# A change to a kernel

A Trainium2 kernel in Tile for eight cores. Each change is traced through the code before it is run; then its result is given, and at the end why.

## The inputs

From the reference program:

~~~python
D_MODEL = 2048
BATCH = 1
SEQ = 512
DEPTH = 1
GRID_W = 64
PLE_DIM = 256
HG_HEADS = 8
HG_DK = 128
HG_DV = 128
HG_W = HG_HEADS * HG_DK
HG_CHUNK = 64
NA_HEADS = 8
NA_HD = 128
NA_W = NA_HEADS * NA_HD
NA_KH = 8
NA_KW = 16
N_IN = 5 * HG_W + 4 * NA_W + 2 * D_MODEL
EPS = 1e-6
NEG = -1e30
F_MIN = 1e-6
kernel_name = "hybrid_hgrn2_natten_gated_encoder"
_SPLITS = [HG_W, 2 * HG_W, 3 * HG_W, 4 * HG_W, 5 * HG_W,
           5 * HG_W + NA_W, 5 * HG_W + 2 * NA_W, 5 * HG_W + 3 * NA_W,
           5 * HG_W + 4 * NA_W, 5 * HG_W + 4 * NA_W + D_MODEL]
_drawn_inputs = setup_float32
def setup_float32(seed: int = 0) -> dict:
    key = jax.random.key(0)
    ks = jax.random.split(key, 16)
    n = jax.random.normal
    f32 = jnp.float32
    return {
        "x": n(ks[0], (BATCH, SEQ, D_MODEL), f32),
        "p": n(ks[1], (DEPTH, BATCH, SEQ, PLE_DIM), f32),
        "norm_g": 1.0 + 0.02 * n(ks[2], (DEPTH, D_MODEL), f32),
        "w_in": n(ks[3], (DEPTH, D_MODEL, N_IN), f32) * D_MODEL ** -0.5,
        "hgrn_lb": n(ks[4], (DEPTH, 2, HG_W), f32),
        "hgrn_onorm": 1.0 + 0.02 * n(ks[5], (DEPTH, HG_DV), f32),
        "na_qnorm": 1.0 + 0.02 * n(ks[6], (DEPTH, NA_HD), f32),
        "na_knorm": 1.0 + 0.02 * n(ks[7], (DEPTH, NA_HD), f32),
        "na_rpb": 0.02 * n(ks[8], (DEPTH, NA_HEADS, 2 * NA_KH - 1, 2 * NA_KW - 1), f32),
        "w_branch_a": n(ks[9], (DEPTH, HG_W, D_MODEL), f32) * HG_W ** -0.5,
        "w_branch_b": n(ks[10], (DEPTH, NA_W, D_MODEL), f32) * NA_W ** -0.5,
        "w_out": n(ks[11], (DEPTH, D_MODEL, D_MODEL), f32) * D_MODEL ** -0.5,
        "ple_norm": 1.0 + 0.02 * n(ks[12], (DEPTH, D_MODEL), f32),
        "w_ple_gate": n(ks[13], (DEPTH, D_MODEL, D_MODEL), f32) * D_MODEL ** -0.5,
        "w_ple": n(ks[14], (DEPTH, PLE_DIM, D_MODEL), f32) * PLE_DIM ** -0.5,
    }
def setup_float32(seed=0):
    import zlib
    import numpy as np
    out = dict(_drawn_inputs(seed))
    spreads = {}
    factors = {'norm_g': 6.518,
     'hgrn_onorm': 24.705,
     'na_qnorm': 8.0,
     'na_knorm': 8.0,
     'na_rpb': 100.382,
     'ple_norm': 200.0,
     'w_ple_gate': 31.584,
     'p': 6.245,
     'w_ple': 6.248}
    for name, (base, spread) in spreads.items():
        noise = np.random.default_rng([zlib.crc32(name.encode()), seed]).standard_normal(out[name].shape)
        drawn = base * np.exp(spread * noise) if base else spread * noise
        out[name] = __import__('jax').numpy.asarray(drawn.astype(out[name].dtype))
    for name, factor in factors.items():
        out[name] = (out[name] * factor).astype(out[name].dtype)
    return out
def setup_inputs():
    return {k: jnp.asarray(v).astype(jnp.bfloat16) for k, v in setup_float32(0).items()}
~~~

## The kernel

This version passes the check below.

~~~python
import heapq
import itertools
import numpy as np
import ml_dtypes
import concourse.bass as bass
from concourse import mybir
from concourse.libnrt import PhysicalAddress
from concourse.replica_groups import get_dma_mask_from_physical, logical_to_physical_core_id
BF = mybir.dt.bfloat16
FH = mybir.dt.float16
F32 = mybir.dt.float32
U8 = mybir.dt.uint8
AF = mybir.ActivationFunctionType
ALU = mybir.AluOpType
AX = mybir.AxisListType
ET = mybir.EngineType
ORDERED = {ET.PE, ET.Activation, ET.Pool, ET.SP, ET.DVE}
EPS = 1e-6
FMIN = 1e-6
NEG = -1e30
ALL8 = ("core_a", "core_b", "hbm")
PSCALE = 64.0
SSCALE = 2.0 ** -16
MC = 6
def input_shard_spec():
    return {
        "na_rpb": (None, ALL8, None, None),
        "w_branch_a": (None, None, ALL8),
        "w_branch_b": (None, None, ALL8),
    }
def view(t, off, dims):
    a = t[:]
    return bass.AP(tensor=a.tensor, offset=a.offset + off, ap=[list(a.ap[0])] + [list(d) for d in dims])
def tables():
    s = np.arange(128)
    lv = np.zeros((128, 7, 128), np.uint8)
    for i in range(7):
        m = 1 << i
        lv[:, i, :] = ((s[:, None] // (2 * m)) == (s[None, :] // (2 * m))) & ((s[:, None] // m) != (s[None, :] // m))
    cm = np.zeros((128, 3, 32, 8), np.float32)
    for n, b in enumerate((0, 1, 3)):
        for q in range(128):
            c = 16 * b + q // 8
            c0 = min(max(c - 8, 0), 48)
            for j in range(32):
                cc = 16 * b - 8 + j
                if not (c0 <= cc < c0 + 16):
                    cm[q, n, j, :] = NEG
    return lv, cm.reshape(128, 768).astype(ml_dtypes.bfloat16)
def kernel(tc, ins, outs):
    nc = tc.nc
    out = outs[0]
    lvn, cmn = tables()
    lv_d = nc.inline_tensor(lvn.reshape(128, 896), name="lvmask")
    cm_d = nc.inline_tensor(cmn, name="colmask")
    w_in = ins["w_in"]
    with (
        tc.sbuf_pool(name="c", bufs=1) as cp,
        tc.sbuf_pool(name="wp", bufs=4) as wp,
        tc.sbuf_pool(name="wk", bufs=2) as wk,
        tc.psum_pool(name="mm", bufs=3) as pmm,
        tc.psum_pool(name="lv", bufs=2) as plv,
        tc.psum_pool(name="ax", bufs=3) as pax,
        tc.tile_pool(name="dr", bufs=1, space=bass.MemoryType.DRAM) as dr,
    ):
        OU = [cp.tile([128, 2, 8, 128], BF, name=f"OU{b}") for b in range(4)]
        SQ = [cp.tile([128, 8, 4], FH, name=f"SQ{h}") for h in range(2)]
        early = tc.sbuf_pool(name="early", bufs=1)
        ep = early.__enter__()
        with tc.manual_schedule(engines=ORDERED):
            prm = cp.tile([16, 128], BF, name="prm")
            prn = cp.tile([128, 5], BF, name="prn")
            nc.gpsimd.dma_start(out=prm[:], in_=ins["norm_g"][0].rearrange("(k p) -> k p", p=128))
            idb = cp.tile([16, 16], BF, name="idb")
            idh = cp.tile([128, 128], FH, name="idh")
            def identity(t, n):
                nc.gpsimd.memset(t[:], 0.0)
                nc.gpsimd.affine_select(out=t[:], in_=t[:], compare_op=ALU.not_equal, fill=1.0, base=0, pattern=[[-1, n]], channel_multiplier=1)
            identity(idb, 16)
            xT = ep.tile([128, 16, 512], BF, name="xT")
            def load_x(c):
                nc.sync.dma_start_transpose(out=xT[:, 2 * c:2 * c + 2, :], in_=ins["x"][0, :, c * 256:(c + 1) * 256])
            load_x(0)
            load_x(1)
            nc.scalar.preload_act_table_set("natural_log_exp_and_others")
            pid_of = {e: e.partition_id() for e in (nc.scalar, nc.gpsimd)}
            wma = wp.tile([128, 16, 256], BF, name="w_m0", tag="wm", bufs=3)
            wv = wp.tile([128, 16, 256], BF, name="wv", tag="wm", bufs=3)
            wmb = wp.tile([128, 16, 256], BF, name="w_m1", tag="wm", bufs=3)
            def load_m(eng, i, k0, k1):
                src = w_in[0, k0 * 128:k1 * 128, bass.ds(pid_of[eng] * 256 + 9216 + 2048 * i, 256)]
                eng.dma_start(out=(wma, wmb)[i][:, k0:k1, :], in_=src.rearrange("(k p) c -> p k c", p=128))
            load_m(nc.scalar, 0, 0, 2)
            load_m(nc.scalar, 0, 2, 4)
            load_m(nc.scalar, 0, 4, 6)
            load_m(nc.scalar, 0, 6, 8)
            load_x(2)
            pid = pid_of[nc.sync] = nc.sync.partition_id()
            def wcol(base, width=128):
                return w_in[0, :, bass.ds(pid * width + base, width)].rearrange("(k p) c -> p k c", p=128)
            wt = {nm: wp.tile([128, 16, 128], BF, name="w_" + nm, tag="w") for nm in ("hf", "hb")}
            def load_wk(nm, base, k0, k1):
                nc.sync.dma_start(out=wt[nm][:, k0:k1, :], in_=wcol(base)[:, k0:k1, :])
            for c in range(3, 8):
                load_x(c)
                if c > 3:
                    load_m(nc.sync, 0, 2 * c, 2 * c + 2)
                load_wk("hf", 2048, 2 * c - 6, 2 * c - 4)
            load_wk("hf", 2048, 10, 16)
            load_wk("hb", 3072, 0, 8)
            load_wk("hb", 3072, 8, 16)
            nhalf = cp.tile([128, 4], F32, name="nhalf")
            rp = cp.tile([1, 512], BF, name="rp")
            load_m(nc.gpsimd, 1, 0, 2)
            nc.gpsimd.memset(nhalf[:], -0.5)
            nc.gpsimd.memset(rp[:], 0.0)
            load_m(nc.gpsimd, 1, 2, 4)
            pace = ep.tile([1, 8], BF, name="pace")
            small = [
                (prn[:, 0:2], ins["ple_norm"][0].rearrange("(j c) -> c j", j=2)[bass.ds(pid_of[nc.gpsimd] * 128, 128), :]),
                (prn[:, 2:3], ins["hgrn_onorm"][0:1, :].rearrange("a c -> c a")),
                (prn[:, 3:4], ins["na_qnorm"][0:1, :].rearrange("a c -> c a")),
                (prn[:, 4:5], ins["na_knorm"][0:1, :].rearrange("a c -> c a")),
                (rp[0:1, 16:481], ins["na_rpb"][0].rearrange("h a b -> h (a b)")),
            ]
            for c in range(2, 8):
                nc.gpsimd.tensor_copy(pace[0:1, c:c + 1], xT[0:1, 2 * c - 2, 0:1])
                load_m(nc.gpsimd, 1, 2 * c, 2 * c + 2)
                if small:
                    dst, src = small.pop(0)
                    nc.gpsimd.dma_start(out=dst, in_=src)
            def load_w(nm, base):
                wt[nm] = wp.tile([128, 16, 128], BF, name="w_" + nm, tag="w")
                nc.sync.dma_start(out=wt[nm][:], in_=wcol(base))
            rpd = dr.tile([1, 512], BF, name="rpd")
            rr_ = wk.tile([1, 512], BF, name="rr_", tag="sq")
            nc.gpsimd.memset(rr_[:], 0.0)
            nc.gpsimd.tensor_copy(view(rr_, 16, [[31, 15], [1, 31]]), view(rp, 46, [[31, 15], [-1, 31]]))
            nc.sync.dma_start(out=rpd[:], in_=rr_[:])
            lvm = cp.tile([128, 7, 128], U8, name="lvm")
            cmk = cp.tile([128, 3, 32, 8], BF, name="cmk")
            load_w("hq", 0)
            load_w("nq", 5120)
            pT = cp.tile([128, 2, 512], BF, name="pT")
            xc = cp.tile([128, 2, 512], BF, name="xc")
            nc.sync.dma_start_transpose(out=pT[:], in_=ins["p"][0, 0])
            for j in range(2):
                nc.sync.dma_start_transpose(out=xc[:, j:j + 1, :], in_=ins["x"][0, :, bass.ds(pid * 128 + 1024 * j, 128)])
            load_w("nk", 6144)
            nc.sync.dma_start(out=wv[:, :, 0:128], in_=wcol(1024))
            nc.sync.dma_start(out=wv[:, :, 128:256], in_=wcol(7168))
            braw = cp.tile([128, 8, 32], BF, name="braw")
            ra = rpd[:]
            for r_ in range(8):
                nc.sync.dma_start(
                    out=braw[7 - r_:128:8, :, :],
                    in_=bass.AP(tensor=ra.tensor, offset=ra.offset + 8 + 31 * r_, ap=[[1, 16], [31, 8], [1, 32]]))
            identity(idh, 128)
            ones = cp.tile([128, 128], BF, name="ones")
            nc.gpsimd.memset(ones[:], 1.0)
            mean = cp.tile([128, 128], BF, name="mean")
            nc.gpsimd.memset(mean[:], 1.0 / 2048)
            epsb = cp.tile([128, 1], F32, name="epsb")
            nc.gpsimd.memset(epsb[:], EPS)
            qn = cp.tile([128, 512], FH, name="qn")
            kn = cp.tile([128, 640], FH, name="kn")
            nc.gpsimd.memset(kn[:, 0:64], 0.0)
            nc.gpsimd.memset(kn[:, 576:640], 0.0)
            vsh = cp.tile([128, 5, 128], FH, name="vsh")
            nc.gpsimd.memset(vsh[0:64, 0, :], 0.0)
            nc.gpsimd.memset(vsh[64:128, 4, :], 0.0)
            nc.gpsimd.dma_start(out=lvm[:].rearrange("p a b -> p (a b)"), in_=lv_d[:])
            nc.gpsimd.dma_start(out=cmk[:].rearrange("p a b c -> p (a b c)"), in_=cm_d[:])
            prt = cp.tile([128, 21], F32, name="prt")
            pg = cp.tile([128, 3], F32, name="pg")
            hT = [cp.tile([128, 512], FH, name=f"hT{k}") for k in range(16)]
            rsb = cp.tile([128, 512], FH, name="rsb")
            pp = pax.tile([128, 21], BF, name="pp", tag="ax")
            tz = pmm.tile([128, 128], BF, name="tz", tag="mm")
            ma_ps = [pmm.tile([128, 512], F32, name="ma_ps", tag="mm") for _ in range(2)]
            mb_ps = pax.tile([128, 512], F32, name="mb_ps", tag="ax")
            mc_ps = plv.tile([128, 512], F32, name="mc_ps", tag="lv")
            hf_ps = pax.tile([128, 512], F32, name="hf_ps", tag="ax")
            zz = ep.tile([128, 128], BF, name="zz")
            nc.vector.memset(zz[:], 0.0)
            Ft = cp.tile([128, 2, 512], F32, name="Ft")
            acc = ep.tile([128, 2, 512], BF, name="acc")
            def busy(n):
                for _ in range(n):
                    nc.tensor.transpose(tz[:], zz[:], zz[:])
            busy(28)
            nc.tensor.transpose(pp[:, 0:16], prm[:], idb[0:16, 0:16])
            busy(5)
            nc.vector.tensor_copy(prt[:, 0:16], pp[:, 0:16])
            sx = {}
            def add(c):
                nc.vector.tensor_tensor(out=acc[:], in0=acc[:], in1=sx[c][:], op=ALU.add)
            def behind(k):
                if k >= 2:
                    nc.tensor.matmul(mb_ps[:], wmb[:, k - 2, 0:128], hT[k - 2][:], start=k == 2, stop=k == 17)
                    if k - 2 < MC:
                        nc.tensor.matmul(mc_ps[:], wmb[:, k - 2, 128:256], hT[k - 2][:], start=k == 2, stop=k - 1 == MC)
                if k >= 6:
                    nc.tensor.matmul(hf_ps[:], wt["hf"][:, k - 6, :], hT[k - 6][:], start=k == 6, stop=False)
            for c in range(8):
                cs = slice(2 * c, 2 * c + 2)
                sx[c] = acc if c == 0 else wk.tile([128, 2, 512], BF, name="sx", tag="rstd")
                nc.scalar.activation(sx[c][:], xT[:, cs, :], AF.Square)
                for k in range(2 * c, 2 * c + 2):
                    nc.vector.tensor_scalar(out=hT[k][:], in0=xT[:, k, :], scalar1=prt[:, k:k + 1], scalar2=None, op0=ALU.mult)
                    for j in range(2):
                        nc.tensor.matmul(ma_ps[j][:], wma[:, k, j * 128:(j + 1) * 128], hT[k][:], start=k == 0, stop=k == 15)
                    behind(k)
                if c > 1:
                    add(c - 1)
            add(7)
            nc.vector.tensor_tensor(out=acc[:, 0, :], in0=acc[:, 0, :], in1=acc[:, 1, :], op=ALU.add)
            pr = pax.tile([128, 512], F32, name="pr", tag="ax")
            nc.tensor.matmul(pr[:], mean[:], acc[:, 0, :], start=True, stop=True)
            for k in (16, 17):
                behind(k)
            for k in range(12, 16):
                nc.tensor.matmul(hf_ps[:], wt["hf"][:, k, :], hT[k][:], start=False, stop=k == 15)
            lg = ep.tile([128, 512], F32, name="lg")
            nc.scalar.activation(lg[:], pr[:], AF.Ln, bias=epsb[:])
            nc.scalar.activation(rsb[:], lg[:], AF.Exp, scale=-0.5)
            nc.scalar.preload_act_table_set("sigmoid_and_others")
            early.__exit__(None, None, None)
            late = tc.sbuf_pool(name="late", bufs=1, reuse_waits="tile")
            lp = late.__enter__()
            clock = [0.0]
            pending = []
            serial = itertools.count()
            def at(delay, fn):
                heapq.heappush(pending, (clock[0] + delay, next(serial), fn))
            def tick(ns):
                clock[0] += ns
                while pending and pending[0][0] <= clock[0]:
                    heapq.heappop(pending)[2]()
            def drain():
                while pending:
                    t, _, fn = heapq.heappop(pending)
                    clock[0] = max(clock[0], t)
                    fn()
            def col_mm(w, c0=0, ks=range(16), ps=None):
                if ps is None:
                    ps = pmm.tile([128, 512], F32, name="ps", tag="mm")
                for n_, k in enumerate(ks):
                    nc.tensor.matmul(ps[:], w[:, k, c0:c0 + 128], hT[k][:], start=n_ == 0, stop=n_ == len(ks) - 1)
                    tick(263)
                return ps
            Kt = cp.tile([128, 2, 512], FH, name="Kt")
            Qt = cp.tile([128, 2, 512], FH, name="Qt")
            early_ks = (0, 1, 2, 3, 4, 5, 6, 7, 14, 15, 12, 8, 13, 9, 10, 11)
            def gate(d, z):
                z0, z = z, wk.tile([128, 512], F32, name="z", tag="rstd")
                nc.vector.tensor_tensor(out=z[:], in0=z0[:], in1=rsb[:], op=ALU.mult)
                nc.scalar.activation(Ft[:, d, :], z[:], AF.Sigmoid)
                nc.scalar.activation(Kt[:, d, :], z[:], AF.Sigmoid, scale=-1.0)
            def floor(d):
                nc.vector.tensor_scalar(out=Ft[:, d, :], in0=Ft[:, d, :], scalar1=FMIN, scalar2=None, op0=ALU.max)
            raw = list(hT)
            hS = [cp.tile([128, 512], FH, name=f"hS{n_}") for n_ in range(4)]
            for n_ in range(4):
                nc.gpsimd.tensor_tensor(out=hS[n_][:], in0=raw[early_ks[12 + n_]][:], in1=rsb[:], op=ALU.mult)
            def conv(n0, n1):
                for k in early_ks[n0:n1]:
                    nc.vector.tensor_tensor(out=hT[k][:], in0=hT[k][:], in1=rsb[:], op=ALU.mult)
            sm = [[lp.tile([128, 512], FH, name=f"sm{i}{j}") for j in range(2)] for i in range(2)]
            def gate_m(ps, dst):
                z = wk.tile([128, 512], F32, name="z", tag="rstd")
                nc.vector.tensor_tensor(out=z[:], in0=ps[:], in1=rsb[:], op=ALU.mult)
                nc.scalar.activation(dst[:], z[:], AF.Sigmoid)
            gate(0, hf_ps)
            gate_m(ma_ps[0], sm[0][0])
            floor(0)
            zb = col_mm(wt["hb"], ks=early_ks)
            conv(0, 6)
            gate_m(ma_ps[1], sm[0][1])
            conv(6, 9)
            gate(1, zb)
            conv(9, 12)
            floor(1)
            gate_m(mb_ps, sm[1][0])
            mc = lp.tile([128, 512], F32, name="mc")
            nc.vector.tensor_tensor(out=mc[:], in0=mc_ps[:], in1=rsb[:], op=ALU.mult)
            for n_ in range(4):
                hT[early_ks[12 + n_]] = hS[n_]
            ps = col_mm(wt["hq"], ks=early_ks)
            nc.gpsimd.memset(SQ[0][:], 0.0)
        OA = [cp.tile([128, 8, 256], FH, name=f"OA{h}") for h in range(2)]
        OB = [cp.tile([128, 8, 256], FH, name=f"OB{h}") for h in range(2)]
        YH = [[cp.tile([128, 8, 256], FH, name=f"YH{h}{j}") for j in range(2)] for h in range(2)]
        XH = [[cp.tile([128, 8, 256], FH, name=f"XH{h}{j}") for j in range(2)] for h in range(2)]
        bufs = OA + OB + YH[0] + YH[1] + XH[0] + XH[1] + SQ
        shared = [t[:] for t in bufs] + [t[:, :, 1:8, :] for t in OU]
        with (
            tc.collective(replica_groups=[list(range(8))], shared_outs=shared, sems=len(bufs)) as cc,
            tc.manual_schedule(engines=ORDERED),
        ):
            def gather(i, mine):
                inc = cc.remote_dma_broadcast_einops(bufs[i][:], mine[:], remote_sem=cc.sems[i], repeat="R p f -> S p R f")
                cc.wait_inc(cc.sems[i], inc, acquire=[bufs[i][:]])
            def to_first(b, split):
                dst = OU[b]
                rows = out[0, b * 128:(b + 1) * 128, :].rearrange("p (j x) -> p j x", j=2)
                got = cc.sems[(0, 1, 3, 5)[b]:]
                for arm in tc.SwitchCoreId([ET.Pool, ET.SP], n=512):
                    rank = arm.logical % 8
                    node = arm.node_id_4
                    first = logical_to_physical_core_id(arm.logical - rank, node)
                    if rank == 0:
                        cores = [logical_to_physical_core_id(arm.logical + r, node) for r in range(1, 8)]
                        inc = sum(bin(get_dma_mask_from_physical(c, first)).count("1") for c in cores)
                        for n_, js in enumerate((slice(0, 1), slice(1, 2)) if split else (slice(0, 2),)):
                            cc.wait_inc(got[n_], inc * (js.stop - js.start), acquire=[dst[:, js, 1:8, :]])
                            nc.sync.dma_start(out=rows[:, js, :], in_=dst[:, js].rearrange("p j r c -> p j (r c)"))
                    else:
                        pa = PhysicalAddress.from_phys(first, node_id=node)
                        mask = get_dma_mask_from_physical(arm.pa.phys, first)
                        for j in range(2):
                            cc.remote_dma(dst[:, j, rank, :], dst[:, j, 0, :], remote_sem=got[j if split else 0], pid=pa.pnc, routing_id=pa.rid,
                                          dma_engine_mask=mask, local_sem=cc.sems[7])
                        if b == 3:
                            cc.wait_inc(cc.sems[7], bin(mask).count("1") * 8, acquire_for_writing=[t[:, :, 0, :] for t in OU],
                                        block_collective=True)
            load_w("hg", 4096)
            kd = lp.tile([128, 512], FH, name="kd")
            Fm = {1: Ft}
            for i in range(1, 8):
                m = 1 << i
                n = 512 // m
                Fm[m] = cp.tile([128, 2, n], F32, name=f"F{m}")
                src = Fm[m // 2]
                nc.gpsimd.tensor_tensor(
                    out=Fm[m][:], in0=view(src, 0, [[2 * n, 2], [2, n]]), in1=view(src, 1, [[2 * n, 2], [2, n]]), op=ALU.mult)
                if i == 1:
                    nc.gpsimd.tensor_tensor(out=kd[:], in0=Kt[:, 0, :], in1=Kt[:, 1, :], op=ALU.add)
            bias = [cp.tile([128, 32, 8], BF, name=f"bias{i}") for i in range(3)]
            og = lp.tile([128, 512], F32, name="og")
            ea = lp.tile([128, 512], F32, name="ea")
            biq = [t[:, i * 256:(i + 1) * 256] for t in (og, ea) for i in range(2)]
            iq = cp.tile([128, 4], F32, name="iq")
            nrq = cp.tile([128, 4], F32, name="nrq")
            def add_bias(i):
                nc.gpsimd.tensor_tensor(out=bias[i][:], in0=view(braw, 31, [[-1, 32], [32, 8]]), in1=cmk[:, i, :, :], op=ALU.add)
            def scale_bias(i):
                for b in ((0,), (1, 2), (3,))[i]:
                    nc.scalar.mul(biq[b], bias[i][:].rearrange("p c r -> p (c r)"), iq[:, b:b + 1])
            load_w("ng", 8192)
            sq_ = lp.tile([128, 512], F32, name="sq_")
            nc.scalar.activation(sq_[:], ps[:], AF.Sigmoid)
            nc.scalar.preload_act_table_set("natural_log_exp_and_others")
            q0 = lp.tile([128, 512], FH, name="q0")
            nc.vector.tensor_tensor(out=q0[:], in0=ps[:], in1=sq_[:], op=ALU.mult)
            nc.vector.tensor_tensor(out=Qt[:, 1, :], in0=q0[:], in1=Ft[:, 0, :], op=ALU.mult)
            nc.vector.tensor_tensor(out=Qt[:, 0, :], in0=q0[:], in1=Ft[:, 1, :], op=ALU.mult)
            nc.vector.tensor_copy(prt[:, 16:21], prn[:])
            nc.vector.tensor_scalar(out=pg[:, 0:2], in0=prt[:, 16:18], scalar1=1.0 / PSCALE, scalar2=None, op0=ALU.mult)
            nc.vector.tensor_scalar(out=pg[:, 2:3], in0=prt[:, 19:20], scalar1=128.0 ** -0.5, scalar2=None, op0=ALU.mult)
            A = cp.tile([128, 4, 512], FH, name="A")
            def dblk():
                return view(A, 0, [[640, 4], [1, 128]])
            def diagonal():
                pd = plv.tile([128, 4, 128], F32, name="pd", tag="lv")
                for j in range(4):
                    sl = slice(j * 128, (j + 1) * 128)
                    nc.tensor.matmul(pd[:, j, :], kd[:, sl], q0[:, sl], start=True, stop=True)
                nc.vector.tensor_tensor(out=dblk(), in0=pd[:], in1=view(idh, 0, [[0, 4], [1, 128]]), op=ALU.mult)
                tick(300)
            def level(i):
                m = 1 << i
                nm_ = 512 // m
                if m <= 64:
                    pd = plv.tile([128, 4, 128], F32, name="pd", tag="lv")
                    for j in range(4):
                        for d in range(2):
                            o = m * (1 - d)
                            dims = [[2 * m, 64 // m], [1, m]]
                            nc.tensor.matmul(view(pd, 128 * j + o, dims), Kt[:, d, j * 128:(j + 1) * 128],
                                             view(Qt, 512 * (1 - d) + 128 * j + o, dims), start=True, stop=True)
                elif m == 128:
                    pd = plv.tile([128, 4, 128], F32, name="pd", tag="lv")
                    for n_, (s_, t_) in enumerate(((0, 1), (1, 0), (2, 3), (3, 2))):
                        d = 0 if s_ < t_ else 1
                        nc.tensor.matmul(pd[:, n_, :], Kt[:, d, s_ * 128:(s_ + 1) * 128],
                                         Qt[:, 1 - d, t_ * 128:(t_ + 1) * 128], start=True, stop=True)
                else:
                    for d in range(2):
                        pd = plv.tile([128, 2, 256], F32, name="pd2", tag="lv")
                        for s2 in range(2):
                            s_ = 2 * d + s2
                            t0 = 256 * (1 - d)
                            nc.tensor.matmul(pd[:, s2, :], Kt[:, d, s_ * 128:(s_ + 1) * 128],
                                             Qt[:, 1 - d, t0:t0 + 256], start=True, stop=True)
                        nc.scalar.copy(A[:, 2 * d:2 * d + 2, 256 * (1 - d):256 * (1 - d) + 256], pd[:])
                if m < 256:
                    F = Fm[m]
                    dq = [[2 * m, nm_ // 2], [1, m]]
                    db = [[2, nm_ // 2], [0, m]]
                    kf = view(Kt, 0, dq)
                    kb = view(Kt, 512 + m, dq)
                    qv = view(Qt, 0, [[512 + m, 2]] + dq)
                    nc.gpsimd.tensor_tensor(out=kf, in0=kf, in1=view(F, 1, db), op=ALU.mult)
                    nc.vector.tensor_tensor(out=qv, in0=qv, in1=view(F, nm_ + 1, [[-(nm_ + 1), 2]] + db), op=ALU.mult)
                    nc.vector.tensor_tensor(out=kb, in0=kb, in1=view(F, nm_, db), op=ALU.mult)
                if i in (2, 3, 4):
                    add_bias(i - 2)
                    at(1200, lambda: scale_bias(i - 2))
                if m <= 64:
                    nc.vector.copy_predicated(dblk(), view(lvm, 128 * i, [[0, 4], [1, 128]]), pd[:])
                elif m == 128:
                    nc.scalar.copy(view(A, 128, [[1280, 2], [384, 2], [1, 128]]),
                                   pd[:].rearrange("p (a b) t -> p a b t", a=2))
                clock[0] += 400
                if i < 8:
                    at(2000, lambda: level(i + 1))
                else:
                    at(1000, try_hg)
            st = {}
            def try_hg():
                if "V" in st:
                    hg_out()
                else:
                    at(500, try_hg)
            at(2900, diagonal)
            at(4400, lambda: level(0))
            def rstd(ps, then):
                sq = wk.tile([128, 512], BF, name="sq", tag="sq")
                nc.scalar.activation(sq[:], ps[:], AF.Square)
                def fin():
                    p2 = pax.tile([128, 512], F32, name="p2", tag="ax")
                    nc.tensor.matmul(p2[:], ones[:], sq[:], start=True, stop=True)
                    r = wk.tile([128, 512], F32, name="rstd", tag="rstd")
                    nc.scalar.activation(r[:], p2[:], AF.Ln, scale=1.0 / 128, bias=epsb[:])
                    nc.scalar.activation(r[:], r[:], AF.Exp, scale=-0.5)
                    tick(263)
                    at(1500, lambda: then(r))
                at(900, fin)
            def normed(ps, dst, gcol, then=None):
                def fin(r):
                    nc.vector.scalar_tensor_tensor(
                        out=dst.rearrange("p (c r) -> p c r", r=8), in0=ps[:].rearrange("p (r c) -> p c r", c=64), scalar=gcol,
                        in1=r[:].rearrange("p (r c) -> p c r", c=64), op0=ALU.mult, op1=ALU.mult)
                    if then:
                        at(2400, then)
                return fin
            P = cp.tile([128, 4, 256], FH, name="P")
            PT = cp.tile([128, 4, 2, 128], FH, name="PT")
            mx = cp.tile([128, 4], F32, name="mx")
            mn = cp.tile([128, 4], F32, name="mn")
            prq = cp.tile([128, 4], F32, name="prq")
            l_ = cp.tile([128, 4], F32, name="l_")
            rl = cp.tile([128, 4], F32, name="rl")
            def scores(pb):
                S = wk.tile([128, 2, 256], F32, name="S", tag="rstd")
                s_ps = pax.tile([128, 2, 256], F32, name="s_ps", tag="ax")
                for bb in range(2):
                    b = pb * 2 + bb
                    nc.tensor.matmul(s_ps[:, bb, :], qn[:, b * 128:(b + 1) * 128], kn[:, b * 128:b * 128 + 256], start=True, stop=True)
                tick(264)
                for bb in range(2):
                    b = pb * 2 + bb
                    nc.vector.tensor_tensor_reduce(
                        out=S[:, bb, :], in0=s_ps[:, bb, :], in1=biq[b],
                        scale=-1.0, scalar=3e38, op0=ALU.add, op1=ALU.min, accum_out=mx[:, b:b + 1])
                nc.vector.tensor_tensor(out=mn[:, 2 * pb:2 * pb + 2], in0=mx[:, 2 * pb:2 * pb + 2], in1=prq[:, 2 * pb:2 * pb + 2], op=ALU.mult)
                for bb in range(2):
                    b = pb * 2 + bb
                    nc.scalar.activation(P[:, b, :], S[:, bb, :], AF.Exp, scale=nrq[:, b:b + 1], bias=mn[:, b:b + 1], accum_out=l_[:, b:b + 1])
                at(4500 if pb else 2000, lambda: soft(pb))
                if pb == 0:
                    at(1500, lambda: scores(1))
            def soft(pb):
                nc.vector.reciprocal(rl[:, 2 * pb:2 * pb + 2], l_[:, 2 * pb:2 * pb + 2])
                for bb in range(2):
                    b = pb * 2 + bb
                    (nc.vector if pb else nc.gpsimd).tensor_scalar(out=P[:, b, :], in0=P[:, b, :], scalar1=rl[:, b:b + 1], scalar2=None, op0=ALU.mult)
                at(1500 if pb else 4400, lambda: p_t(pb))
            def p_t(pb):
                pt = pax.tile([128, 2, 2, 128], FH, name="pt", tag="ax")
                for bb in range(2):
                    for h in range(2):
                        nc.tensor.transpose(pt[:, bb, h, :], P[:, pb * 2 + bb, h * 128:(h + 1) * 128], idh[:])
                nc.scalar.copy(PT[:, 2 * pb:2 * pb + 2], pt[:])
                tick(264)
            def query(ps):
                sq = wk.tile([128, 512], BF, name="sq", tag="sq")
                nc.scalar.activation(sq[:].rearrange("p (c r) -> p r c", r=8), ps[:].rearrange("p (r c) -> p r c", c=64), AF.Square)
                nc.vector.tensor_scalar(out=qn[:].rearrange("p (c r) -> p c r", r=8), in0=ps[:].rearrange("p (r c) -> p c r", c=64),
                                        scalar1=pg[:, 2:3], scalar2=None, op0=ALU.mult)
                def fin():
                    p2 = pax.tile([128, 4], F32, name="p2", tag="ax")
                    for b in range(4):
                        nc.tensor.matmul(p2[:, b:b + 1], sq[:, b * 128:(b + 1) * 128], ones[:, 0:1], start=True, stop=True)
                    nc.scalar.activation(prq[:], p2[:], AF.Ln, scale=1.0 / 128, bias=epsb[:])
                    nc.scalar.activation(iq[:], prq[:], AF.Exp, scale=0.5)
                    nc.scalar.activation(prq[:], prq[:], AF.Exp, scale=-0.5)
                    nc.vector.tensor_scalar(out=nrq[:], in0=prq[:], scalar1=-1.0, scalar2=None, op0=ALU.mult)
                    tick(70)
                at(900, fin)
            for nm, dst, gcol, then in (("nq", qn[:], pg[:, 2:3], None), ("nk", kn[:, 64:576], prt[:, 20:21], lambda: scores(0))):
                ps = col_mm(wt[nm], ks=early_ks)
                if nm == "nq":
                    query(ps)
                else:
                    rstd(ps, normed(ps, dst, gcol, then))
                if nm == "nq":
                    wa = wp.tile([128, 8, 256], BF, name="wa", tag="w")
                    nc.sync.dma_start(out=wa[:], in_=ins["w_branch_a"][0].rearrange("(k p) c -> p k c", p=128))
                else:
                    wb = wp.tile([128, 8, 256], BF, name="wb", tag="w")
                    nc.sync.dma_start(out=wb[:], in_=ins["w_branch_b"][0].rearrange("(k p) c -> p k c", p=128))
            def load_halves(dst, src, js=(0, 1), eng=nc.sync):
                for j in js:
                    eng.dma_start(out=dst[:, :, j * 128:(j + 1) * 128],
                                  in_=src[0, :, bass.ds(pid_of[eng] * 128 + 1024 * j, 128)].rearrange("(k p) c -> p k c", p=128))
            wl = cp.tile([128, 2, 256], BF, name="wl")
            load_halves(wl, ins["w_ple"])
            wo = wp.tile([128, 16, 256], BF, name="wo", tag="wm", bufs=3)
            wg = wp.tile([128, 16, 256], BF, name="wg", tag="wm", bufs=3)
            load_halves(wo, ins["w_out"], (0,))
            V = cp.tile([128, 4, 128], FH, name="V")
            nvN = cp.tile([128, 4, 128], FH, name="nvN")
            vd = dr.tile([640, 128], FH, name="vd")
            va = vd[:]
            for jp in range(2):
                ps = pmm.tile([128, 2, 256], F32, name="psv", tag="mm")
                for jj in range(2):
                    j = jp * 2 + jj
                    for k in range(16):
                        nc.tensor.matmul(ps[:, jj, :], hT[k][:, j * 128:(j + 1) * 128], wv[:, k, :], start=k == 0, stop=k == 15)
                        tick(132)
                nc.scalar.copy(nvN[:, jp * 2:jp * 2 + 2, :], ps[:, :, 128:256])
                nc.scalar.copy(V[:, jp * 2:jp * 2 + 2, :], ps[:, :, 0:128])
                for rr in range(2):
                    nc.sync.dma_start(
                        out=bass.AP(tensor=va.tensor, offset=va.offset + (64 + 4 * jp + rr) * 128, ap=[[1024, 64], [256, 2], [1, 128]]),
                        in_=nvN[rr * 64:(rr + 1) * 64, 2 * jp:2 * jp + 2, :])
            load_halves(wo, ins["w_out"], (1,))
            nc.sync.dma_start(out=vsh[:, 1:4, :], in_=vd[128:512, :].rearrange("(j p) d -> p j d", p=128))
            nc.sync.dma_start(out=vsh[64:128, 0, :], in_=vd[64:128, :])
            nc.sync.dma_start(out=vsh[0:64, 4, :], in_=vd[512:576, :])
            load_halves(wg, ins["w_ple_gate"], (0,))
            obm = [cp.tile([128, 256], FH, name=f"obm{h}") for h in range(2)]
            oam = [cp.tile([128, 256], FH, name=f"oam{h}") for h in range(2)]
            obs = lp.tile([128, 512], F32, name="obs")
            def pv():
                obp = pax.tile([128, 512], F32, name="obp", tag="ax")
                for b in range(4):
                    for h in range(2):
                        nc.tensor.matmul(obp[:, b * 128:(b + 1) * 128], vsh[:, b + h, :], PT[:, b, h, :], start=h == 0, stop=h == 1)
                nc.vector.tensor_copy(obs[:], obp[:])
                st["obs"] = True
                tick(530)
            at(8000, pv)
            def hg_out():
                op = pax.tile([128, 512], F32, name="op", tag="ax")
                for s_ in range(4):
                    nc.tensor.matmul(op[:], V[:, s_, :], A[:, s_, :], start=s_ == 0, stop=s_ == 3)
                sq = wk.tile([128, 512], BF, name="sq", tag="sq")
                nc.scalar.activation(sq[:], op[:], AF.Square)
                nc.vector.tensor_scalar(out=og[:], in0=op[:], scalar1=prt[:, 18:19], scalar2=None, op0=ALU.mult)
                tick(1050)
                def norm():
                    p2 = pax.tile([128, 512], F32, name="p2", tag="ax")
                    nc.tensor.matmul(p2[:], ones[:], sq[:], start=True, stop=True)
                    r = wk.tile([128, 512], F32, name="rstd", tag="rstd")
                    nc.scalar.activation(r[:], p2[:], AF.Ln, scale=1.0 / 128, bias=epsb[:])
                    tick(263)
                    finish(r)
                def finish(r):
                    if "e" not in st:
                        at(300, lambda: finish(r))
                        return
                    g = st["e"]
                    nc.scalar.activation(g[:], g[:], AF.Ln)
                    nc.scalar.activation(g[:], g[:], AF.Exp, scale=-1.0)
                    nc.scalar.activation(r[:], r[:], AF.Exp, scale=-0.5)
                    nc.scalar.preload_act_table_set("sigmoid_and_others")
                    nc.vector.tensor_tensor(out=og[:], in0=st["psa"][:], in1=og[:], op=ALU.mult)
                    nc.vector.tensor_tensor(out=og[:], in0=og[:], in1=g[:], op=ALU.mult)
                    for h in range(2):
                        hs = slice(h * 256, (h + 1) * 256)
                        nc.vector.tensor_tensor(out=oam[h][:], in0=og[:, hs], in1=r[:, hs], op=ALU.mult)
                        gather(h, oam[h])
                at(900, norm)
            st["V"] = True
            psa = col_mm(wt["hg"])
            nc.scalar.activation(ea[:], psa[:], AF.Exp, scale=-1.0)
            nc.vector.tensor_scalar(out=ea[:], in0=ea[:], scalar1=1e30, scalar2=1.0, op0=ALU.min, op1=ALU.add)
            st["psa"], st["e"] = psa, ea
            sgb = wk.tile([128, 2, 256], F32, name="sg", tag="rstd")
            gb = lp.tile([128, 2, 256], F32, name="g_ng")
            for h in range(2):
                hs = slice(h * 256, (h + 1) * 256)
                psb = pmm.tile([128, 256], F32, name="psb", tag="mm")
                for k in range(16):
                    nc.tensor.matmul(psb[:], wt["ng"][:, k, :], hT[k][:, hs], start=k == 0, stop=k == 15)
                    tick(132)
                if h:
                    drain()
                nc.scalar.activation(sgb[:, h, :], psb[:], AF.Sigmoid)
                nc.vector.tensor_tensor(
                    out=gb[:, h, :].rearrange("p (r c) -> p r c", c=64), in0=obs[:].rearrange("p (c r) -> p r c", r=8)[:, 4 * h:4 * h + 4, :],
                    in1=psb[:].rearrange("p (r c) -> p r c", c=64), op=ALU.mult)
                nc.vector.tensor_tensor(out=obm[h][:], in0=sgb[:, h, :], in1=gb[:, h, :], op=ALU.mult)
                gather(2 + h, obm[h])
            load_halves(wg, ins["w_ple_gate"], (1,), nc.gpsimd)
            pw = lp.tile([128, 4, 256], FH, name="pw")
            def ple2(b2):
                ps = pax.tile([128, 2, 256], F32, name="pwp", tag="ax")
                for bb in range(2):
                    b = b2 * 2 + bb
                    for kk in range(2):
                        nc.tensor.matmul(ps[:, bb, :], pT[:, kk, b * 128:(b + 1) * 128], wl[:, kk, :], start=kk == 0, stop=kk == 1)
                nc.vector.tensor_copy(pw[:, b2 * 2:b2 * 2 + 2, :], ps[:])
            at(1000, lambda: ple2(0))
            at(2500, lambda: ple2(1))
            xg = lp.tile([128, 2, 512], FH, name="xg")
            for j in range(2):
                nc.gpsimd.tensor_scalar(out=xg[:, j, :], in0=xc[:, j, :], scalar1=pg[:, j:j + 1], scalar2=None, op0=ALU.mult)
            ps = col_mm(wmb, 128, range(MC, 16))
            nc.vector.tensor_tensor(out=mc[:], in0=ps[:], in1=mc[:], op=ALU.add)
            nc.scalar.activation(sm[1][1][:], mc[:], AF.Sigmoid)
            drain()
            for h in range(2):
                hs = slice(h * 256, (h + 1) * 256)
                tt = {}
                for i, (w, O) in enumerate(((wa, OA[h]), (wb, OB[h]))):
                    for j in range(2):
                        py = (pax, pmm)[i].tile([128, 256], F32, name="py", tag=("ax", "mm")[i])
                        for r_ in range(8):
                            nc.tensor.matmul(py[:], w[:, r_, j * 128:(j + 1) * 128], O[:, r_, :], start=r_ == 0, stop=r_ == 7)
                        t1 = wk.tile([128, 256], F32, name="t1", tag=f"t{i}")
                        nc.vector.tensor_tensor(out=t1[:], in0=py[:], in1=sm[i][j][:, hs], op=ALU.mult)
                        tt[i, j] = t1
                        if i:
                            ym = wk.tile([128, 256], FH, name="ym", tag="ym")
                            nc.vector.tensor_tensor(out=ym[:], in0=tt[0, j][:], in1=t1[:], op=ALU.add)
                            gather(4 + 2 * h + j, ym)
            KS = list(range(0, 16, 2)) + list(range(1, 16, 2))
            xt = [None, None]
            x2h = [wk.tile([128, 2, 256], FH, name="x2h", tag="x2h") for h in range(2)]
            sqx = [wk.tile([128, 2, 256], BF, name="sqx", tag="sqx") for h in range(2)]
            r2 = [wk.tile([128, 2], F32, name="r2", tag="r2") for h in range(2)]
            ss = [wk.tile([128, 2], F32, name="ss", tag="ss") for h in range(2)]
            def ssq_out(h):
                xt[h] = plv.tile([128, 2, 256], FH, name="xt", tag="lv")
                for tb in range(2):
                    for j in range(2):
                        nc.tensor.transpose(xt[h][:, tb, j * 128:(j + 1) * 128], x2h[h][:, j, tb * 128:(tb + 1) * 128], idh[:])
                for tb in range(2):
                    nc.scalar.activation(sqx[h][:, tb, :], xt[h][:, tb, :], AF.Square, accum_out=ss[h][:, tb:tb + 1])
            def ssq_send(h):
                sm_ = wk.tile([128, 4], FH, name="sm_", tag="sm_")
                nc.vector.tensor_scalar(out=sm_[:, 0:2], in0=ss[h][:], scalar1=SSCALE, scalar2=None, op0=ALU.mult)
                nc.vector.scalar_tensor_tensor(out=sm_[:, 2:4], in0=ss[h][:], scalar=SSCALE, in1=sm_[:, 0:2],
                                               op0=ALU.mult, op1=ALU.subtract)
                gather(12 + h, sm_)
            def rs2(h):
                s2 = wk.tile([128, 2], F32, name="s2", tag="s2")
                nc.vector.tensor_reduce(out=s2[:], in_=SQ[h][:].rearrange("p r (l t) -> p t r l", t=2), axis=AX.XY, op=ALU.add)
                nc.vector.tensor_scalar(out=s2[:], in0=s2[:], scalar1=1.0 / (2048 * PSCALE * PSCALE * SSCALE), scalar2=EPS / (PSCALE * PSCALE),
                                        op0=ALU.mult, op1=ALU.add)
                nc.gpsimd.tensor_tensor(out=r2[h][:], in0=s2[:], in1=nhalf[:, 0:2], op=ALU.pow)
            for h in range(2):
                for j in range(2):
                    cs = slice(j * 128, (j + 1) * 128)
                    px = pmm.tile([128, 256], F32, name="px", tag="mm")
                    for n_, k in enumerate(KS):
                        nc.tensor.matmul(px[:], wo[:, k, cs], YH[h][k % 2][:, k // 2, :], start=n_ == 0, stop=n_ == 15)
                        if n_ == 12 and h == 1 and j == 0:
                            ssq_out(0)
                    xm = wk.tile([128, 256], FH, name="xm", tag="xm")
                    hs = slice(h * 256, (h + 1) * 256)
                    nc.vector.scalar_tensor_tensor(out=xm[:], in0=px[:], scalar=pg[:, j:j + 1], in1=xg[:, j, hs], op0=ALU.mult, op1=ALU.add)
                    gather(8 + 2 * h + j, xm)
                    nc.vector.tensor_tensor(out=x2h[h][:, j, :], in0=px[:], in1=xc[:, j, hs], op=ALU.add)
                    if h == 1 and j == 0:
                        ssq_send(0)
            for h in range(2):
                for tb in range(2):
                    b = 2 * h + tb
                    for c0, w in (((0, 256),), ((0, 128), (128, 128)), ((0, 128), (128, 128)), ((0, 128), (128, 64), (192, 64)))[b]:
                        c1 = c0 + w
                        pz = pmm.tile([128, w], F32, name="pz", tag="mm")
                        for k in range(16):
                            nc.tensor.matmul(pz[:], XH[h][k // 8][:, k % 8, tb * 128:(tb + 1) * 128], wg[:, k, c0:c1], start=k == 0, stop=k == 15)
                            if k == 8 and b == 0:
                                rs2(0)
                            if k == 10 and b == 0:
                                ssq_out(1)
                            if k == 8 and b == 1 and c0 == 0:
                                rs2(1)
                        if b == 0:
                            ssq_send(1)
                        gz = wk.tile([128, w], FH, name="gz", tag="gz")
                        nc.scalar.activation(gz[:], pz[:], AF.Sigmoid, scale=r2[h][:, tb:tb + 1])
                        t3 = wk.tile([128, w], FH, name="t3", tag="t3")
                        nc.vector.tensor_tensor(out=t3[:], in0=gz[:], in1=pw[:, b, c0:c1], op=ALU.mult)
                        if w == 256:
                            nc.vector.tensor_tensor(out=OU[b][:, :, 0, :], in0=t3[:].rearrange("p (j c) -> p j c", c=128),
                                                    in1=xt[h][:, tb, :].rearrange("p (j c) -> p j c", c=128), op=ALU.add)
                        else:
                            nc.vector.tensor_tensor(out=OU[b][:, c0 // 128, 0, c0 % 128:c0 % 128 + w], in0=t3[:], in1=xt[h][:, tb, c0:c1], op=ALU.add)
                    to_first(b, b >= 1)
        late.__exit__(None, None, None)
~~~

## The check

Each version is built for the chip and then run in the instruction-level simulator with its race detector on. The run must end, and the outputs must be finite and agree with the reference within bounds. A version can fail by a data race, a semaphore race, a deadlock, NaN or inf, wrong values, a read of memory that it has not written, or a refusal by the build. The simulator fills memory that was never written with NaN and refuses most reads of bytes that still belong to an earlier tile. Tile gives a tile its slot at its first write; tiles of one tag take their slots in the order in which the code first writes them, while other ready work may be reordered; a deadlock over slots is found when the kernel is built.

## Change 1, to the kernel above

~~~diff
--- before.py
+++ after.py
@@ -553,7 +553,7 @@
                 nc.vector.tensor_copy(obs[:], obp[:])
                 st["obs"] = True
                 tick(530)
-            at(8000, pv)
+            at(9000, pv)
             def hg_out():
                 op = pax.tile([128, 512], F32, name="op", tag="ax")
                 for s_ in range(4):
~~~

### Trace

1. The diff has one hunk: `at(8000, pv)` becomes `at(9000, pv)`. Nothing is added to any engine, and no shape, pool tag or semaphore changes. What moves is the point of the emitted program where `pv` lands. `pv` takes `obp` (pax, tag "ax"), reads `vsh` and `PT`, and writes `obs` (pool `late`).

2. Who reads `obs`? Only the gate loop does, through `in0=obs[:].rearrange(...)`, once per h. That loop has `if h: drain()`, so the forced flush exists only for h=1. For h=0, `pv` must already have fired from a `tick`. Python emits the read immediately, with no test of `st["obs"]`. The question is whether the emission clock reaches the new due time within the sixteenth `tick(132)` of h=0.

3. Clock to the V loop. The hb and hq `col_mm` calls give 2 × 4208 = 8416. Due: diagonal 11316, level 0 12816.
 - nq: tick 12 is 11572, diagonal adds 300, giving 11872. Tick 16 is 12924, level 0 adds 400, giving 13324; level 1 due 15324. The query `fin` is due 14224.
 - nk: tick 4 is 14376, `fin` adds 70, giving 14446. Tick 8 is 15498, level 1 gives 15898; level 2 due 17898. Tick 16 is 18002, level 2 gives 18402; level 3 due 20402, `scale_bias(0)` due 19202. The rstd `fin` is due 19302.

4. V loop, 64 ticks of 132 from 18402.
 - Tick 7: 19326, `scale_bias(0)` and `fin` run, +263 = 19589; `then` due 21089.
 - Tick 14: 20513, level 3, 20913; level 4 due 22913.
 - Tick 16: 21177, `then`; scores(0) due 23577.
 - Tick 30: 23025, level 4, 23425; level 5 due 25425.
 - Tick 32: 23689, scores(0), +264 = 23953; scores(1) due 25453, soft(0) due 25953.
 - Tick 44: 25537, level 5, 25937; scores(1) follows at once, 26201, with soft(0) nested. p_t(0) due 30601, soft(1) due 30701, level 6 due 27937.
 - Tick 58: 28049, level 6, 28449; level 7 due 30449.
 - Tick 64: 28449 + 6 × 132 = 29241.
 The `scale_bias` calls add no time.

5. The changed line runs at 29241. `pv` was due 37241 and is now due 38241.

6. `col_mm(wt["hg"])`, 16 ticks of 263.
 - Tick 5: 30556, level 7 gives 30956; p_t(0) is then due and adds 264, giving 31220, with soft(1) nested. p_t(1) due 32720, level 8 due 32956.
 - Tick 11: 32798, p_t(1) gives 33062; nested level 8 gives 33462; try_hg due 34462.
 - Tick 15: 34514. `st["V"] = True` precedes this call, so `hg_out` runs: +1050 = 35564; norm due 36464.
 - Tick 16: 35827.
 `PT` is therefore emitted in full before either version of `pv`; that ordering is not the problem.

7. Gate loop, h=0, from 35827. Tick 5 is 36487, norm adds 263, giving 36750. `finish` finds `"e"` set and emits gathers 0 and 1, with no tick. Eleven ticks remain: 36750 + 1452 = 38202. The old due time 37241 falls inside this run (tick 9, 37278). The new 38241 is 39 beyond the last tick.

8. Near margin, so the last links are checked again: 33462 + 4 × 263 = 34514; + 1050 + 263 = 35827; + 660 + 263 + 1452 = 38202. The sum holds. No other pending entry remains that could add time, since norm and finish queue nothing when `"e"` is present.

9. Consequence: with h=0, `drain()` is skipped and the `tensor_tensor` into `gb[:, 0]` reads `obs` columns before any emitted write to `obs`. `pv` fires only at the first tick of h=1, 38334. Tile derives dependencies from accesses in traced order, so it cannot turn this read into a wait on a later write. `obs` has not had its first write and so has no slot of its own yet; whatever bytes are meant were never written under that name.

10. Other places: h=1 does have `pv` before its read, and `obp` turns over in "ax" in order. Neither rescues h=0, whose `obm[0]` is gathered to all cores.

11. Forecast: the decisive fault is the h=0 read of `obs` ahead of its only writer, certain because the emission order is fixed in Python. It should be met as a read of unwritten memory. A builder refusal or NaN downstream are lesser alternatives for how the same fault is reported.

Verdict before the run: it reads memory that it has not written, or goes out of bounds (chance of passing: 4 in 100).

### Result

The version read memory that it had not written, or went out of bounds.

~~~text
concourse.bass_interp.WorkerFailure: Worker process crashed during simulation: 1 (exit code 1), 2 (exit code 1), 3 (exit code 1), 4 (exit code 1), 5 (exit code 1), 6 (exit code 1), 7 (exit code 1), 8 (exit code 1)
Worker 1 raised RuntimeError: Attempt to read data for sbuf tensor obs_847 (id: 141) accessed memory that's potentially conflicting with
- xT_134 (line 80, id: 16)
(The other workers' errors are in this exception's `raised`, and on stderr.)
~~~

## Trying a fix

Steps 7 to 9 found it: 38241 lies past 38202, so h=0 reads `obs` before `pv` writes it. The message's obs_847 (id: 141) is that tile, unwritten, on bytes of xT_134 (line 80, id: 16). A repair must flush `pv` before both reads; `if h:` exempts the first.

~~~diff
--- before.py
+++ after.py
@@ -599,6 +599,5 @@
                     nc.tensor.matmul(psb[:], wt["ng"][:, k, :], hT[k][:, hs], start=k == 0, stop=k == 15)
                     tick(132)
-                if h:
-                    drain()
+                drain()
                 nc.scalar.activation(sgb[:, h, :], psb[:], AF.Sigmoid)
                 nc.vector.tensor_tensor(
~~~

With `at(9000, pv)` kept, only `pv` is pending after the sixteen matmuls of h=0. The flush emits it there, so `obs` is written before its first read. The order of the tiles in tag "ax" and of the VectorE work around `finish` stays as in the passing kernel, and `ple2` is queued only later. The new risk is a slot wait behind `psb`, but `pv` needs no `psb` result and only an "ax" slot, so a deadlock is unlikely. Chance of passing: 95 in 100.

The patched version passed the check.

The run confirms that emitting `pv` before the h=0 read clears the refusal; the patched version was not run on a chip. It cures the fault and keeps `at(9000, pv)`. "A repair must flush `pv`" is too strong: a due time after `p_t(1)` has run and of at most 38202 would also do. Against the passing kernel, it gives up emitting `pv` between the h=0 matmuls. `pv` still reads `PT` without testing that `p_t` ran.

## Why change 1 failed

Tile takes dependencies from the order in which the code emits accesses, so a read emitted before the tile's one write has no write to wait for. Before the change, only the delay protected the h=0 read: `pv` fired at tick 9 of that loop.

A chip would be harmed too (not run): `obm[0]` would be built from stale bytes and gathered to every core.

The trace in hindsight. The forecast was right, and steps 7 and 8 decided it. The result settles the report left open in step 11: not a build refusal and not a NaN, but a refused read of bytes that count as those of `xT`, which step 9 foresaw only as bytes never written under that name. No step rested on left-out lines; step 9 used the stated rule that a tile gets its slot at its first write.

To carry over. When a delay in a hand-kept emission queue changes, run the clock to the first reader of what the callback writes, nested additions included, and check that the callback fires before that reader unless a drain or test forces it. Check too that the writes of what the callback itself reads are emitted before it.
